# A change to a kernel

A Trainium2 kernel in Tile. Each change is traced through the code before it is run; then its result is given, and at the end why.

## The inputs

From the reference program:

~~~python
D_MODEL = 1024
BATCH = 1
SEQ = 512
DEPTH = 1
DEC_BATCH = 8
DEC_SEQ = 4
PAST_LEN = 1024
PAGE_SIZE = 128
A_HEADS = 8
A_HEAD_DIM = 64
A_WIDTH = A_HEADS * A_HEAD_DIM
B_HEADS = 4
B_KEY_DIM = 128
B_VAL_DIM = 128
B_KEY_WIDTH = B_HEADS * B_KEY_DIM
B_WIDTH = B_HEADS * B_VAL_DIM
MIX_WIDTH = A_WIDTH + B_WIDTH
PROJ_SPLITS = (A_WIDTH, A_WIDTH, A_WIDTH, B_KEY_WIDTH, B_KEY_WIDTH, B_WIDTH, B_WIDTH)
IN_WIDTH = 3 * A_WIDTH + 2 * B_KEY_WIDTH + 2 * B_WIDTH
MOBA_BLOCK = 256
MOBA_TOPK = 3
Q_CHUNK = 64
HG_CHUNK = 16
N_BUCKETS = 32
REL_MAX_DIST = 4096
D_FF = 2816
NORM_EPS = 1e-6
NEG_INF = -1e30
kernel_name = 'hymba_moba_hgrn2_macaron_step'
_drawn_inputs = setup_inputs
def setup_inputs(seed: int = 0) -> dict:
    key = jax.random.key(seed)
    ks = jax.random.split(key, 24)
    n_pages = PAST_LEN // PAGE_SIZE
    n_used = DEC_BATCH * n_pages
    n_phys = n_used + n_used // 4
    def nrm(k, shape, scale):
        return scale * jax.random.normal(k, shape, jnp.float32)
    def gain(k, shape):
        return 1.0 + 0.02 * jax.random.normal(k, shape, jnp.float32)
    page_table = jax.random.permutation(ks[5], n_phys)[:n_used].reshape(DEC_BATCH, n_pages).astype(jnp.int32)
    return {
        'x_prompt': nrm(ks[0], (BATCH, SEQ, D_MODEL), 1.0),
        'x_sample': nrm(ks[1], (DEC_BATCH, DEC_SEQ, D_MODEL), 1.0),
        'cache_k': nrm(ks[2], (DEPTH, n_phys, PAGE_SIZE, A_HEADS, A_HEAD_DIM), 1.0),
        'cache_v': nrm(ks[3], (DEPTH, n_phys, PAGE_SIZE, A_HEADS, A_HEAD_DIM), 1.0),
        'state_hgrn': nrm(ks[4], (DEPTH, DEC_BATCH, B_HEADS, B_KEY_DIM, B_VAL_DIM), 0.5),
        'page_table': page_table,
        'rel_bias_table': nrm(ks[6], (N_BUCKETS, A_HEADS), 0.5),
        'lb_logits': nrm(ks[7], (DEPTH + 1, B_KEY_WIDTH), 1.0),
        'ffn1_norm': gain(ks[8], (DEPTH, D_MODEL)),
        'ffn1_gate': nrm(ks[9], (DEPTH, D_MODEL, D_FF), D_MODEL ** -0.5),
        'ffn1_up': nrm(ks[10], (DEPTH, D_MODEL, D_FF), D_MODEL ** -0.5),
        'ffn1_down': nrm(ks[11], (DEPTH, D_FF, D_MODEL), D_FF ** -0.5),
        'mix_norm': gain(ks[12], (DEPTH, D_MODEL)),
        'w_in': nrm(ks[13], (DEPTH, D_MODEL, IN_WIDTH), D_MODEL ** -0.5),
        'q_norm': gain(ks[14], (DEPTH, A_HEAD_DIM)),
        'k_norm': gain(ks[15], (DEPTH, A_HEAD_DIM)),
        'hgrn_out_norm': gain(ks[16], (DEPTH, B_WIDTH)),
        'w_out': nrm(ks[17], (DEPTH, MIX_WIDTH, D_MODEL), MIX_WIDTH ** -0.5),
        'ffn2_norm': gain(ks[18], (DEPTH, D_MODEL)),
        'ffn2_gate': nrm(ks[19], (DEPTH, D_MODEL, D_FF), D_MODEL ** -0.5),
        'ffn2_up': nrm(ks[20], (DEPTH, D_MODEL, D_FF), D_MODEL ** -0.5),
        'ffn2_down': nrm(ks[21], (DEPTH, D_FF, D_MODEL), D_FF ** -0.5),
    }
def setup_inputs(seed=0):
    import zlib
    import numpy as np
    out = dict(_drawn_inputs(seed))
    spreads = {}
    factors = {'ffn1_norm': 6.325,
     'q_norm': 200.0,
     'k_norm': 26.833,
     'hgrn_out_norm': 159.987,
     'ffn2_norm': 26.22,
     'rel_bias_table': 57.36,
     'cache_k': 3.148,
     'cache_v': 3.152}
    for name, (base, spread) in spreads.items():
        noise = np.random.default_rng([zlib.crc32(name.encode()), seed]).standard_normal(out[name].shape)
        drawn = base * np.exp(spread * noise) if base else spread * noise
        out[name] = __import__('jax').numpy.asarray(drawn.astype(out[name].dtype))
    for name, factor in factors.items():
        out[name] = (out[name] * factor).astype(out[name].dtype)
    return out
~~~

## The kernel

This version passes the check below. Parts that the changes do not touch are left out, as marked.

~~~python
from contextlib import ExitStack
import numpy as np
import concourse.bacc as bacc
import concourse.bass as bass
import concourse.tile as tile
from concourse import mybir
from concourse.bass_utils import run_bass_kernel_spmd
F32 = mybir.dt.float32
F32R = mybir.dt.float32r
I32 = mybir.dt.int32
U8 = mybir.dt.uint8
AF = mybir.ActivationFunctionType
ALU = mybir.AluOpType
AX = mybir.AxisListType
PSUM = bass.MemoryType.PSUM
DRAM = bass.MemoryType.DRAM
D = 1024
KD = D // 128
SEQ = 512
DB = 8
DS = 4
NS = DB * DS
T = SEQ + NS
HT = T // 2
FF = 2816
NFF = FF // 128
FGROUPS = ((0, 8), (8, 8), (16, 6))
AW = 512
HEADS = 8
HD = 64
BH = 4
PAST = 1024
PAGE = 128
NPHYS = 80
EPS = 1e-6
NEG = -1e30
SCALE = HD ** -0.5
COLS = {"qa": 0, "ka": 512, "va": 1024, "qb": 1536, "fb": 2048, "ib": 2560, "gb": 3072}
BUCKET_STARTS = (16, 23, 32, 46, 64, 91, 128, 182, 256, 363, 512, 725, 1024)
RLEN = 1155
RTOP = 1027
RWIN = 639
MAGIC = 1597463007.0
NZ = 4
MANUAL = True
IN_ORDER = [(n, int(j)) for n, j in (x.split(":") for x in (
# ... lines 47 to 76 left out
class Engine:
    BASE = {"dve": 0.07, "act": 0.1, "pool": 0.15}
    ELEM = {"dve": 1.04e-3, "act": 0.83e-3, "pool": 2.0e-3}
    def __init__(self, order, part, real):
        self.order, self.part, self.real = order, part, real
    @staticmethod
    def tensors(args, kw):
        for x in list(args) + list(kw.values()):
            t = getattr(x, "tensor", x)
            if hasattr(t, "name") and hasattr(x, "shape"):
                yield t.name
    @staticmethod
    def free(ap):
        n = 1
        for d in ap.shape[1:]:
            n *= d
        return n
    def __getattr__(self, op):
        real = getattr(self.real, op)
        def call(*args, **kw):
            r = real(*args, **kw)
            names = list(self.tensors(args, kw))
            if op == "dma_start":
                self.order.dma(self.part, 4 * args[1].shape[0] * self.free(args[1]), names)
            elif op == "indirect_dma_start":
                self.order.dma(self.part, 4 * args[0].shape[0] * self.free(args[0]),
                               names + [args[3].ap.tensor.name], 1.0)
            else:
                self.order.spend(self.part, self.cost(op, args, kw), names, op)
            return r
# ... lines 107 to 120 left out
class Order:
    def __init__(self):
        self.free = dict.fromkeys(("pe", "dve", "act", "pool", "sp", "dma"), 0.0)
        self.written, self.touched, self.slots = {}, {}, {}
        self.t = 0.0
        self.count = 0
        self.chains = []
    def born(self, pool, tag, bufs, name):
        q = self.slots.setdefault((id(pool), tag), [])
        if len(q) == bufs:
            old = q.pop(0)
            self.written[name] = self.touched[name] = self.touched.get(old, 0.0)
        q.append(name)
    def start(self, part, names):
        s = self.free[part]
        for i, n in enumerate(names):
            t = self.touched.get(n, 0.0) if i == 0 else self.written.get(n, 0.0)
            s = max(s, t + 0.1)
        return s
# ... lines 140 to 157 left out
    def dma(self, part, size, names, cost=0.06):
        s = self.start(part, names)
        self.free[part] = s + cost
        e = max(self.free["dma"], s + cost + 1.5) + size / 330e3
        self.free["dma"] = e
        for n in names:
            self.touched[n] = max(e, self.touched.get(n, 0.0))
        self.written[names[0]] = e + 0.3
    def spawn(self, gen, prio=0):
        self.count += 1
        c = {"gen": gen, "ready": self.t, "prio": prio, "wait": None, "n": self.count}
        self.chains.append(c)
    def step(self, c):
        self.t = c["ready"]
        try:
            c["wait"] = next(c["gen"])
        except StopIteration:
            self.chains.remove(c)
        c["ready"] = self.t
    def run(self, backbone):
        wait, done = None, False
        def able(c):
            return c["wait"] is None or c["wait"]()
        while not done or self.chains:
            now = self.free["pe"]
            ready = [c for c in self.chains if able(c)]
            due = [c for c in ready if c["ready"] <= now]
            if due:
                self.step(min(due, key=lambda c: (c["prio"], c["n"])))
            elif not done and (wait is None or wait()):
                self.t = 0.0
                try:
# ... lines 190 to 192 left out
            else:
                assert ready, "every chain waits for another"
                c = min(ready, key=lambda c: c["ready"])
                self.free["pe"] = max(now, c["ready"])
                self.step(c)
class Core:
    def __init__(self, nc, order):
        self.tensor = Engine(order, "pe", nc.tensor)
        self.vector = Engine(order, "dve", nc.vector)
        self.scalar = Engine(order, "act", nc.scalar)
        self.gpsimd = Engine(order, "pool", nc.gpsimd)
        self.sync = Engine(order, "sp", nc.sync)
        self.allow_non_contiguous_dma = nc.allow_non_contiguous_dma
class Build:
    def __init__(self, tc, a, o, ctx):
        self.tc, self.a, self.o, self.ctx = tc, a, o, ctx
        self.order = Order()
        self.nc = Core(tc.nc, self.order)
        self.n = 0
    def tl(self, pool, shape, tag, dt=F32, bufs=1):
        self.n += 1
        t = pool.tile(list(shape), dt, name=f"{tag}_{self.n}", tag=tag, bufs=bufs)
        self.order.born(pool, tag, bufs, t.name)
        return t
    def mm2(self):
        return self.tl(self.ps, [128, 2, 512], "mm", bufs=2)
    def sm(self):
        return self.tl(self.ps, [128, 512], "sm", bufs=4)
    @staticmethod
    def halves(x):
        return x.rearrange("p (h t) -> p h t", h=2)
    @staticmethod
    def tiles(x):
        return x.rearrange("p (i c) -> p i c", i=4)
    def weight_blocks(self):
        a, out = self.a, []
        def block(m, r0, nk, c0):
            out.append((m[r0:r0 + 128 * nk, c0:c0 + 128], nk))
        def ffn(p):
            for g0, ng in FGROUPS:
                for f in range(g0, g0 + ng):
                    block(a[p + "_gate"][0], 0, KD, 128 * f)
                    block(a[p + "_up"][0], 0, KD, 128 * f)
                for m in range(KD):
                    block(a[p + "_down"][0], 128 * g0, ng, 128 * m)
        ffn("ffn1")
        for n, j in IN_ORDER:
            block(a["w_in"][0], 0, KD, COLS[n] + 128 * j)
        for m in range(KD):
            block(a["w_out"][0], 0, KD, 128 * m)
        ffn("ffn2")
        return out
    def w_dma(self):
        if self.w_loaded < len(self.blocks):
            src, nk = self.blocks[self.w_loaded]
            raw = self.tl(self.wp, [128, 8, 128], "raw", bufs=2)
            self.nc.sync.dma_start(raw[:, :nk], src.rearrange("(k p) m -> p k m", p=128))
            self.w_raw.append((raw, nk))
            self.w_loaded += 1
    def w_split(self):
        if self.w_raw:
            nc = self.nc
            raw, nk = self.w_raw.pop(0)
            hi = self.tl(self.wp, [128, 8, 128], "whi", F32R, bufs=2)
            lo = self.tl(self.wp, [128, 8, 128], "wlo", F32R, bufs=2)
            nc.scalar.copy(hi[:, :nk], raw[:, :nk])
            nc.vector.tensor_tensor(lo[:, :nk], raw[:, :nk], hi[:, :nk].bitcast(F32), op=ALU.subtract)
            self.w_ready.append((hi, lo))
    def weights_start(self):
        self.blocks = self.weight_blocks()
        self.w_loaded, self.w_raw, self.w_ready = 0, [], []
        self.w_dma()
        self.w_dma()
    def next_w(self):
        if not self.w_ready:
            self.w_split()
            self.w_dma()
        w = self.w_ready.pop(0)
        self.w_split()
        self.w_dma()
        return w
    def gemm(self, ps, x, nk):
        nc = self.nc
        hi, lo = self.next_w()
        for k in range(nk):
            xh, xl = x[k]
            for i, (ww, xx) in enumerate(((hi, xh), (hi, xl), (lo, xh))):
                for h in range(2):
                    nc.tensor.matmul(ps[:, h, :HT], ww[:, k], xx[:, h * HT:(h + 1) * HT],
                                     start=k == 0 and i == 0, stop=k == nk - 1 and i == 2)
            yield
    def split_x(self, src, k, scale):
        nc = self.nc
        hi = self.tl(self.xp, [128, T], f"xh{k}", F32R)
        lo = self.tl(self.xp, [128, T], f"xl{k}", F32R)
        if scale is None:
            nc.scalar.copy(hi, src)
            nc.vector.tensor_tensor(lo, src, hi.bitcast(F32), op=ALU.subtract)
        else:
            nc.scalar.activation(hi, src, AF.Identity, scale=scale)
            nc.vector.scalar_tensor_tensor(lo, src, scale, hi.bitcast(F32), op0=ALU.mult, op1=ALU.subtract)
        return hi, lo
    def rsqrt(self, src, scale, n, tag):
        nc = self.nc
        v = self.tl(self.sp, [128, n], "v_" + tag)
        nc.vector.tensor_scalar(v, src, scale, EPS, op0=ALU.mult, op1=ALU.add)
        yi = self.tl(self.sp, [128, n], "y_" + tag, I32, bufs=2)
        t = self.tl(self.sp, [128, n], "t_" + tag)
        nc.vector.tensor_scalar(yi, v.bitcast(I32), 1, None, op0=ALU.logical_shift_right)
        nc.vector.tensor_scalar(yi, yi, -1.0, MAGIC, op0=ALU.mult, op1=ALU.add)
        y = yi.bitcast(F32)
        for _ in range(3):
            nc.vector.tensor_tensor(t, y, y, op=ALU.mult)
            nc.vector.scalar_tensor_tensor(t, t, -0.5, v, op0=ALU.mult, op1=ALU.mult)
            nc.vector.scalar_tensor_tensor(y, t, 1.5, y, op0=ALU.add, op1=ALU.mult)
        return y
    TOK0 = (0, 128, 256, 384, T - 128)
    def norm_add(self, m, x):
        nc = self.nc
        if m == 0:
            self.sq = self.tl(self.sp, [128, T], "sqsum")
            nc.scalar.activation(self.sq, x, AF.Square)
        else:
            s = self.tl(self.sp, [128, T], "sq1", bufs=2)
            nc.scalar.activation(s, x, AF.Square)
            nc.gpsimd.tensor_tensor(self.sq, self.sq, s, op=ALU.add)
    def norm(self):
        nc = self.nc
        self.R = None
        yield
        pa, pb = self.sm(), self.sm()
        for i, t0 in enumerate(self.TOK0):
            p = pa[:, 128 * i:128 * i + 128] if i < 4 else pb[:, :128]
            nc.tensor.matmul(p, self.sq[:, t0:t0 + 128], self.ones, start=True, stop=True)
        v = self.tl(self.sp, [128, 5], "nv")
        nc.vector.tensor_copy(v[:, :4], self.tiles(pa)[:, :, 0])
        nc.vector.tensor_copy(v[:, 4:], pb[:, :1])
        r = self.rsqrt(v, 1.0 / D, 5, "n")
        yield
        pa, pb = self.sm(), self.sm()
        for i in range(5):
            p = pa[:, 128 * i:128 * i + 128] if i < 4 else pb[:, :128]
            nc.tensor.matmul(p, r[:, i:i + 1].to_broadcast([128, 128]), self.ident, start=True, stop=True)
        R = self.tl(self.sp, [128, T], "R")
        nc.vector.tensor_copy(R[:, :SEQ], pa)
        nc.scalar.copy(R[:, SEQ:], pb[:, 96:128])
        self.R = R
    def have_R(self):
        return self.R is not None
    def ffn(self, pool, x, xg, done, aside=None):
        nc = self.nc
        for g0, ng in FGROUPS:
            hs = []
            for f in range(g0, g0 + ng):
                pg = self.mm2()
                yield from self.gemm(pg, xg, KD)
                yield self.have_R
                t = self.tl(pool, [128, T], "t_g", bufs=2)
                nc.vector.tensor_tensor(self.halves(t), pg[:, :, :HT], self.halves(self.R), op=ALU.mult)
                s = self.tl(pool, [128, T], "t_s", bufs=2)
                nc.scalar.activation(s, t, AF.Silu)
                nc.vector.tensor_tensor(s, s, self.R, op=ALU.mult)
                pu = self.mm2()
                yield from self.gemm(pu, xg, KD)
                h = self.tl(pool, [128, T], "t_h", bufs=2)
                nc.vector.tensor_tensor(self.halves(h), pu[:, :, :HT], self.halves(s), op=ALU.mult)
                hi = self.tl(pool, [128, T], f"hh{f - g0}", F32R)
# ... lines 360 to 372 left out
    def setup(self):
        nc, a, ctx, tc = self.nc, self.a, self.ctx, self.tc
        self.cp = ctx.enter_context(tc.tile_pool(name="const", bufs=1))
        self.sp = ctx.enter_context(tc.tile_pool(name="small", bufs=1))
        self.wp = ctx.enter_context(tc.tile_pool(name="weights", bufs=1))
        self.xp = ctx.enter_context(tc.tile_pool(name="xg", bufs=1))
        self.ps = ctx.enter_context(tc.tile_pool(name="psum", bufs=1, space=PSUM))
        self.dp = ctx.enter_context(tc.tile_pool(name="scratch", bufs=1, space=DRAM))
        fc = self.cp.tile([128, 142], F32, name="fc")
        nc.sync.dma_start(fc, a["fconst"])
        self.ident = fc[:, :128]
# ... lines 384 to 386 left out
        self.ones = self.cp.tile([128, 128], F32, name="ones")
        nc.vector.memset(self.ones, 1.0)
        self.gains = self.cp.tile([128, 3, KD], F32, name="gains")
    def small_loads(self, rp):
        nc, a = self.nc, self.a
        self.lm = self.cp.tile([128, 7, 64], U8, name="lm")
        self.lmi = rp.tile([128, 7, 64], I32, name="lmi")
        nc.sync.dma_start(self.lmi, a["lmask"].rearrange("p (l c) -> p l c", l=7))
        with nc.allow_non_contiguous_dma(reason="small vectors laid over partitions"):
            self.qkg = self.cp.tile([128, 2], F32, name="qkg")
            for i, n in enumerate(("k_norm", "q_norm")):
                for h in range(2):
                    nc.sync.dma_start(self.qkg[64 * h:64 * h + 64, i:i + 1], a[n].rearrange("l d -> d l"))
            self.gkrow = self.cp.tile([128, 2, HD], F32, name="gkrow")
            for h in range(2):
                nc.sync.dma_start(self.gkrow[:, h], bass.AP(tensor=a["k_norm"].tensor, offset=a["k_norm"].offset,
                                                            ap=[[0, 128], [1, HD]]))
            self.hgain = self.cp.tile([128, BH], F32, name="hgain")
            nc.sync.dma_start(self.hgain, a["hgrn_out_norm"].rearrange("l (h v) -> v (l h)", h=BH))
            self.lbl = self.cp.tile([128, 2, BH], F32, name="lbl")
            for i in range(2):
                nc.sync.dma_start(self.lbl[:, i], a["lb_logits"][i].rearrange("(h k) -> k h", h=BH))
            self.pt = self.cp.tile([128, DB], I32, name="pt")
            for j in range(PAST // PAGE):
                src = a["page_table"]
                nc.sync.dma_start(self.pt[16 * j:16 * j + 16],
                                  bass.AP(tensor=src.tensor, offset=src.offset + j, ap=[[0, 16], [8, DB]]))
        self.ic = self.cp.tile([128, 5], I32, name="ic")
        nc.sync.dma_start(self.ic, a["iconst"])
        self.tab = rp.tile([33, HEADS], F32, name="tab")
        nc.vector.memset(self.tab[32:33], NEG)
        nc.sync.dma_start(self.tab[:32], a["rel_bias_table"])
        self.oh = rp.tile([33, RLEN], F32, name="oh")
        nc.sync.dma_start(self.oh, a["onehot"])
        self.rs = rp.tile([HEADS, RLEN], F32, name="rsb")
    def small_setup(self):
# ... lines 423 to 425 left out
        mx = self.cp.tile([128, BH], F32, name="lbmax")
# ... lines 427 to 429 left out
        nc.scalar.activation(lbl, lbl, AF.Exp)
        nc.vector.tensor_tensor(mx, lbl[:, 0], lbl[:, 1], op=ALU.add)
        nc.vector.reciprocal(mx, mx)
        fs = self.cp.tile([128, 3, BH], F32, name="fscale")
        nc.vector.scalar_tensor_tensor(fs[:, 0], lbl[:, 1], 0.5, mx, op0=ALU.mult, op1=ALU.mult)
        nc.vector.tensor_scalar(fs[:, 1], fs[:, 0], -1.0, 1.0, op0=ALU.mult, op1=ALU.add)
        nc.vector.tensor_scalar(fs[:, 2], fs[:, 0], -1.0, None, op0=ALU.mult)
        self.fs = fs
        self.idx = self.cp.tile([128, DB, 4], I32, name="idx")
        for q in range(4):
            nc.vector.scalar_tensor_tensor(self.idx[:, :, q], self.pt, 64.0,
                                           self.ic[:, q:q + 1].to_broadcast([128, DB]), op0=ALU.mult, op1=ALU.add)
        for c0 in range(0, RLEN, 512):
            n = min(512, RLEN - c0)
            p = self.sm()
            nc.tensor.matmul(p[:HEADS, :n], self.tab, self.oh[:, c0:c0 + n], start=True, stop=True)
            nc.vector.tensor_copy(self.rs[:, c0:c0 + n], p[:HEADS, :n])
        rd = self.dp.tile([HEADS, RLEN], F32, name="rbias")
        nc.sync.dma_start(rd, self.rs)
        self.rp = self.dp.tile([HEADS, 128, RWIN], F32, name="rprompt")
        nc.sync.dma_start(self.rp, bass.AP(tensor=rd.tensor, offset=rd.offset + RLEN - RWIN,
                                           ap=[[RLEN, HEADS], [0, 128], [1, RWIN]]))
        self.rq = self.dp.tile([HEADS, DS, RLEN], F32, name="rsample")
        nc.sync.dma_start(self.rq, bass.AP(tensor=rd.tensor, offset=rd.offset,
                                           ap=[[RLEN, HEADS], [0, DS], [1, RLEN]]))
    def load_x(self, p, x):
        nc, a = self.nc, self.a
        xs = []
        for i in range(4):
            t = p.tile([128, D], F32, name=f"xin{i}")
            nc.sync.dma_start(t, a["x_prompt"][0, 128 * i:128 * i + 128])
            xs.append(t)
        s = p.tile([NS, D], F32, name="xins")
        nc.sync.dma_start(s, a["x_sample"].rearrange("b t d -> (b t) d"))
        with nc.allow_non_contiguous_dma(reason="gains over partitions"):
            for i, n in enumerate(("ffn1_norm", "mix_norm", "ffn2_norm")):
                nc.scalar.dma_start(self.gains[:, i], a[n].rearrange("l (k p) -> p (l k)", p=128))
        self.weights_start()
        pss = self.sm()
        for k in range(KD):
            nc.tensor.transpose(pss[:, NS * k:NS * k + NS], s[:, 128 * k:128 * k + 128], self.ident[:NS, :NS])
        xg = []
        for k in range(KD):
            ps = self.sm()
            for i in range(4):
                nc.tensor.transpose(ps[:, 128 * i:128 * i + 128], xs[i][:, 128 * k:128 * k + 128], self.ident)
            nc.vector.tensor_copy(x[k][:, :SEQ], ps)
            nc.vector.tensor_copy(x[k][:, SEQ:], pss[:, NS * k:NS * k + NS])
            xg.append(self.split_x(x[k], k, self.gains[:, 0, k:k + 1]))
            self.norm_add(k, x[k])
        return xg
    def ffn1(self, xspill):
        nc = self.nc
        with self.tc.tile_pool(name="ffn1", bufs=1) as pool, self.tc.tile_pool(name="relb", bufs=1) as rp:
            x = [pool.tile([128, T], F32, name=f"x{k}") for k in range(KD)]
            with self.tc.tile_pool(name="xin", bufs=1) as p:
                xg = self.load_x(p, x)
            self.order.spawn(self.norm())
            self.R = None
            self.small_loads(rp)
            out = []
            def done(m):
                out.append(self.split_x(x[m], m, self.gains[:, 1, m:m + 1]))
                self.norm_add(m, x[m])
                nc.sync.dma_start(xspill[m], x[m])
            yield from self.ffn(pool, x, xg, done, self.small_setup)
        self.R = None
        self.order.spawn(self.norm())
        self.xg = out
    def project(self, pool, tag, scale=None, bufs=1):
        nc = self.nc
        ps = self.mm2()
        yield from self.gemm(ps, self.xg, KD)
        yield self.have_R
        z = self.tl(pool, [128, T], tag, bufs=bufs)
        if scale is None:
            nc.vector.tensor_tensor(self.halves(z), ps[:, :, :HT], self.halves(self.R), op=ALU.mult)
        else:
            nc.vector.scalar_tensor_tensor(self.halves(z), ps[:, :, :HT], scale, self.halves(self.R),
                                           op0=ALU.mult, op1=ALU.mult)
        return z
    def to_tokens(self, z, dst, dst_s, eng=None):
        nc = self.nc
        ps, p2 = self.sm(), self.sm()
        for i in range(4):
            nc.tensor.transpose(ps[:, 128 * i:128 * i + 128], z[:, 128 * i:128 * i + 128], self.ident)
        nc.tensor.transpose(p2[:NS, :128], z[:, SEQ:], self.ident)
        nc.scalar.copy(dst, self.tiles(ps))
        nc.vector.tensor_copy(dst_s, p2[:NS, :128])
    def pair_qk(self, j, zk, zq):
        nc, mp = self.nc, self.mp
        yield
        p1, p2, p3 = self.sm(), self.sm(), self.sm()
        for z, p in ((zk, p1), (zq, p2)):
            for i in range(4):
                nc.tensor.transpose(p[:, 128 * i:128 * i + 128], z[:, 128 * i:128 * i + 128], self.ident)
        nc.tensor.transpose(p3[:, :128], zk[:, T - 128:], self.ident)
        nc.tensor.transpose(p3[:, 128:256], zq[:, T - 128:], self.ident)
        ms = self.tl(self.sp, [128, 20], "ms_qk")
        for p, n, c in ((p1, 512, 0), (p3, 256, 16), (p2, 512, 8)):
            sq = self.tl(self.sp, [128, T], "sq1", bufs=2)
            nc.scalar.activation(sq[:, :n], p[:, :n], AF.Square)
            nc.vector.tensor_reduce(ms[:, c:c + n // HD], sq[:, :n].rearrange("p (c d) -> p c d", d=HD),
                                    axis=AX.X, op=ALU.add)
        kt = self.tl(mp, [128, 5, 128], "kt")
        nc.scalar.copy(kt[:, :4], self.tiles(p1))
        nc.scalar.copy(kt[:, 4], p3[:, :128])
        qn = self.tl(mp, [128, T], "qn", bufs=2)
        nc.scalar.activation(qn, zq, AF.Identity, scale=self.qkg[:, 1:2])
        r = self.rsqrt(ms, 1.0 / HD, 20, "qk")
        rq = self.tl(mp, [128, 8], "rq", bufs=2)
# ... lines 541 to 547 left out
        yield
        p1, p2, p3 = self.sm(), self.sm(), self.sm()
        for i in range(4):
            nc.tensor.transpose(p1[:, 128 * i:128 * i + 128], kt[:, i], self.ident)
# ... lines 552 to 556 left out
        nc.scalar.activation(kn, p1, AF.Identity, scale=self.qkg[:, 0:1])
# ... lines 558 to 571 left out
    def pair_v(self, j, z):
        nc, mp = self.nc, self.mp
        yield
        vt = self.tl(mp, [128, 4, 128], "vt", bufs=2)
        self.to_tokens(z, vt, self.vs[:, 128 * j:128 * j + 128])
        nc.sync.dma_start(self.o["v_prompt"][0, 0].rearrange("(i p) h d -> p i (h d)", p=128)
                          [:, :, 128 * j:128 * j + 128], vt)
        self.vts[j] = vt
        self.nv += 1
        self.z_free += 1
        if self.nv == 4:
            nc.sync.dma_start(self.o["v_sample"][0].rearrange("b t h d -> (b t) (h d)"), self.vs)
    def bias_load(self, j):
        for hh in range(2):
            B = self.tl(self.mp, [128, 512], f"bias{hh}", bufs=self.NBIAS)
            self.nc.sync.dma_start(B, bass.AP(tensor=self.rp.tensor,
                                              offset=self.rp.offset + (2 * j + hh) * 128 * RWIN + 127,
                                              ap=[[RWIN - 1, 128], [1, 512]]))
            self.bias[2 * j + hh] = B
# ... lines 591 to 630 left out
    def prompt_pair(self, j):
        yield lambda: self.nqk > j and self.nv > j and self.done_prompt >= j
        for i in range(4):
            self.order.spawn(self.prompt_tile(j, i), 1)
        yield lambda: self.ntile[j] == 4
        if j + self.NBIAS < 4:
            self.bias_load(j + self.NBIAS)
        self.done_prompt += 1
    def sample_setup(self):
        nc, mp = self.nc, self.mp
        self.KS = mp.tile([128, 4, NS], F32, name="KS")
        self.QB = mp.tile([128, DB * 32 + 24], F32, name="QB")
        nc.gpsimd.memset(self.QB, 0.0)
        self.vs = mp.tile([NS, 512], F32, name="vs")
        self.AS = mp.tile([128, 4, NS], F32, name="AS")
        sb = mp.tile([128, PAST + DS], F32, name="sbias")
        nat = self.tl(mp, [128, PAST + NS], "SC", bufs=2)
        nc.gpsimd.memset(nat, 0.0)
        for h in range(HEADS):
            r0 = 32 * (h // 2) + 4 * (h % 2)
            nc.sync.dma_start(nat[r0:r0 + 4, :PAST + DS],
                              bass.AP(tensor=self.rq.tensor, offset=self.rq.offset + h * DS * RLEN + 3,
                                      ap=[[RLEN - 1, DS], [1, PAST + DS]]))
        nc.gpsimd.tensor_copy(sb[:, :PAST].rearrange("p (i q) -> p i q", i=8),
                              nat[:, :PAST].rearrange("p (q i) -> p i q", i=8))
        nc.gpsimd.tensor_copy(sb[:, PAST:], nat[:, PAST:PAST + DS])
        self.sbias = sb
    def gather(self, src, b, q, tag, bufs):
        t = self.tl(self.mp, [128, 1024], tag, bufs=bufs)
        rows = src[0].rearrange("n (r s) h d -> (n r) (s h d)", s=2)
        self.nc.gpsimd.indirect_dma_start(t, None, rows,
                                          bass.IndirectOffsetOnAxis(ap=self.idx[:, b, q:q + 1], axis=0))
        return t.rearrange("p (s c) -> p s c", s=2)
    def load_k(self, b, q):
        self.kq[b, q] = self.gather(self.a["cache_k"], b, q, "K", self.NK)
    def load_v(self, b, q):
        self.vq[b, q] = self.gather(self.a["cache_v"], b, q, "V", self.NV)
    @staticmethod
    def ahead(b, q, n):
        x = 4 * b + q + n
        return (x // 4, x % 4) if x < 4 * DB else None
    def sample_scores(self, b):
        nc, mp = self.nc, self.mp
        SC = self.tl(mp, [128, PAST + NS], "SC", bufs=2)
        G = self.tl(mp, [128, 5, 4], "G", bufs=2)
        for q in range(4):
            K = self.kq.pop((b, q))
            KT = self.tl(mp, [128, 4, 2, 128], "KT", bufs=self.NKT)
# ... lines 679 to 691 left out
            S = self.sm()[:, :256]
# ... lines 693 to 706 left out
    def sample_rest(self, b):
        nc, mp = self.nc, self.mp
        SC, G = self.scored.pop(b)
# ... lines 710 to 728 left out
        PT = self.tl(mp, [128, 8 * 32 + 24], "PT")
        nc.gpsimd.memset(PT[:, 256:], 0.0)
        PO = self.tl(mp, [NS, 32 + 24], "PO")
# ... lines 732 to 739 left out
        ps = self.sm()
# ... lines 741 to 748 left out
        for q in range(4):
            V = self.vq.pop((b, q))
# ... lines 751 to 770 left out
        self.rest_done = b + 1
    def samples_scores(self):
        yield lambda: self.nqk == 4
        for b in range(DB):
            if b >= 2:
                yield lambda b=b: self.soft_done >= b - 1
            yield from self.sample_scores(b)
            yield
    def samples_rest(self):
        for b in range(DB):
            yield lambda b=b: b in self.scored and self.nv == 4
            yield from self.sample_rest(b)
            yield
    def hgrn_head(self, h, zf, zq, zi):
# ... lines 785 to 796 left out
        V = self.tl(mp, [128, 4, 128], "hV")
# ... lines 798 to 803 left out
        def lr(x, n, w):
            v = x[:, :n].rearrange("p (m two w) -> p m two w", two=2, w=w)
            return v[:, :, 0], v[:, :, 1]
        def prepare(lv):
            w = 1 << lv
            n = T if lv < 2 else SEQ
            if lv == 0:
                KH = k
            else:
                KH = self.tl(mp, [128, T], "hkh", bufs=2)
# ... lines 814 to 817 left out
            QH = self.tl(mp, [128, T // 2], "hqh", bufs=2)
# ... lines 819 to 826 left out
        at = self.tl(mp, [128, 4, 128], "at")
# ... lines 828 to 835 left out
        ps, p2 = self.sm(), self.sm()
# ... lines 837 to 844 left out
        for lv in range(9):
            w = 1 << lv
            KH, QH = hold
# ... lines 848 to 876 left out
            else:
                for i in range(2):
                    nc.tensor.matmul(ps[:, 256 * i:256 * i + 256], KH[:, 128 * i:128 * i + 128], QH[:, :256],
                                     start=True, stop=True)
                nc.scalar.copy(b256, ps.rearrange("p (i j c) -> p i j c", i=2, j=2))
            yield
        po, pos = self.sm(), self.sm()
        for g in range(2):
            for part in range(2):
                for c in range(4):
                    b = 4 * g + c
                    x, y = (qp, s0[g][:, c]) if part == 0 else (ats, Vs)
                    nc.tensor.matmul(pos[32 * c:32 * c + 32, 128 * g:128 * g + 128], x[:, DS * b:DS * b + 32], y,
                                     start=part == 0, stop=part == 1)
        oS = self.tl(mp, [128, 2, 128], "oS")
        nc.scalar.copy(oS, pos[:, :256].rearrange("p (g v) -> p g v", g=2))
        for i in range(4):
            terms = [(at[:, i], V[:, i])]
            if i % 2:
                terms.append((b128[:, i // 2], V[:, i - 1]))
            if i >= 2:
                terms += [(b256[:, s, i - 2], V[:, s]) for s in range(2)]
            for n, (aa, vv) in enumerate(terms):
                nc.tensor.matmul(po[:, 128 * i:128 * i + 128], aa, vv, start=n == 0, stop=n == len(terms) - 1)
        ot = self.tl(mp, [128, 4, 128], "ot")
        ms = self.tl(mp, [128, 6], "ms")
        sq = self.tl(self.sp, [128, T], "sq1", bufs=2)
        nc.scalar.copy(ot, self.tiles(po))
        for i in range(4):
            nc.scalar.activation(sq[:, 128 * i:128 * i + 128], ot[:, i], AF.Square, accum_out=ms[:, i:i + 1])
# ... lines 907 to 914 left out
        nc.vector.tensor_tensor(oS, oS, r[:, 4:, None].to_broadcast([128, 2, 128]), op=ALU.mult)
        pend = pre[:, SEQ:].rearrange("p (b t) -> p b t", b=DB)[:, :, 3:4]
        yield
        ps = self.sm()
        for i in range(4):
            nc.tensor.matmul(ps[:, :128], kt[:, i], V[:, i], start=i == 0, stop=i == 3)
        sf = self.tl(mp, [128, 128], "sf")
        nc.scalar.copy(sf, ps[:, :128])
        nc.sync.dma_start(self.o["state_prompt"][0, 0, h], sf)
        for g in range(2):
            vm = self.tl(mp, [NS, 4, 128], "hkt")
# ... lines 926 to 928 left out
            nc.gpsimd.tensor_tensor(s, s, pend[:, 4 * g:4 * g + 4].to_broadcast([128, 4, 128]), op=ALU.mult)
            yield
            if g == 0:
                p1, p2 = self.sm(), self.sm()
                for i in range(4):
                    nc.tensor.transpose(p1[:, 128 * i:128 * i + 128], ot[:, i], self.ident)
                for i in range(2):
                    nc.tensor.transpose(p2[:, 128 * i:128 * i + 128], oS[:, i], self.ident)
                gn, rec = self.hgain[:, h:h + 1], self.rec[h]
                rs = rec[:, SEQ:].rearrange("p (b t) -> p b t", b=DB)
                x = p2[:, :256].rearrange("p (b x) -> p b x", b=DB)[:, :, :DS]
                if h in self.rec_set:
                    nc.vector.scalar_tensor_tensor(rec[:, :SEQ], p1, gn, rec[:, :SEQ], op0=ALU.mult, op1=ALU.mult)
                    nc.vector.scalar_tensor_tensor(rs, x, gn, rs, op0=ALU.mult, op1=ALU.mult)
                else:
                    nc.scalar.activation(rec[:, :SEQ], p1, AF.Identity, scale=gn)
                    nc.vector.tensor_scalar(rs, x, gn, None, op0=ALU.mult)
                self.rec_set.add(h)
            ps = self.sm()
            nc.tensor.matmul(ps, kts, vm.rearrange("p b v -> p (b v)"), start=True, stop=True)
            nc.vector.tensor_tensor(s, s, ps.rearrange("p (b v) -> p b v", b=4), op=ALU.add)
            nc.sync.dma_start(self.o["state_sample"][0, 4 * g:4 * g + 4, h].rearrange("b k v -> k b v"), s)
        self.heads_done = h + 1
    def gate(self, j, z):
        nc = self.nc
        first = j not in self.rec_set
        t = self.rec[j] if first else self.tl(self.sp, [128, T], "sq1", bufs=2)
        nc.scalar.activation(t, z, AF.Tanh)
        nc.vector.scalar_tensor_tensor(t, t, 1.0, z, op0=ALU.add, op1=ALU.mult)
        if not first:
            nc.vector.tensor_tensor(self.rec[j], self.rec[j], t, op=ALU.mult)
        self.rec_set.add(j)
    def heads(self):
        for h in range(BH):
            yield lambda h=h: h in self.zs
            yield from self.hgrn_head(h, *self.zs.pop(h))
            yield
    NBIAS, NK, NV, NKT = 1, 2, 4, 1
    def mix(self):
        nc = self.nc
        with self.tc.tile_pool(name="mix", bufs=1) as mp:
            self.mp = mp
            self.attn = [mp.tile([128, T], F32, name=f"attn{j}") for j in range(4)]
            self.rec = [mp.tile([128, T], F32, name=f"rec{j}") for j in range(4)]
            self.pair, self.vts, self.bias, self.kq, self.vq = {}, {}, {}, {}, {}
            self.scored, self.zs = {}, {}
            self.ntile = [0] * 4
            self.nqk = self.nv = self.done_prompt = self.soft_done = self.rest_done = 0
            self.heads_done = 0
            self.rec_set = set()
            self.z_used, self.z_free = 0, 0
            self.sample_setup()
            for j in range(self.NBIAS):
                self.bias_load(j)
            spawn = self.order.spawn
            for j in range(4):
                spawn(self.prompt_pair(j), 1)
            for i in range(self.NK):
                self.load_k(i // 4, i % 4)
            for i in range(self.NV):
                self.load_v(i // 4, i % 4)
            spawn(self.heads(), 0)
            spawn(self.samples_rest(), 2)
            spawn(self.samples_scores(), 3)
            zp = {}
            for n, j in IN_ORDER:
                if n == "gb":
                    yield lambda: self.z_used - self.z_free < NZ
                    z = yield from self.project(mp, "z", 0.5, bufs=NZ)
                    self.z_used += 1
                    self.z_free += 1
                    self.gate(j, z)
                    continue
                if n in ("ka", "va"):
                    yield lambda j=j: j < 2 or self.done_prompt >= j - 1
                if n != "gb":
                    yield lambda: self.z_used - self.z_free < NZ
                z = yield from self.project(mp, "z", 0.5 if n in ("fb", "qb") else None, bufs=NZ)
                self.z_used += 1
                zp[n, j] = z
                if n == "qa":
                    c = self.order.spawn(self.pair_qk(j, zp["ka", j], z), 0)
                elif n == "va":
                    self.order.spawn(self.pair_v(j, z), 0)
                elif n == "ib":
                    self.zs[j] = (zp["fb", j], zp["qb", j], z)
            yield lambda: self.rest_done == DB and self.heads_done == BH and self.done_prompt == 4
            for j in range(4):
                nc.vector.tensor_copy(self.attn[j][:, SEQ:], self.AS[:, j])
            self.mixed = [self.split_x(self.attn[k] if k < 4 else self.rec[k - 4], k, None) for k in range(8)]
    def ffn2(self, xspill):
        nc = self.nc
        with self.tc.tile_pool(name="ffn2", bufs=1) as pool:
            x = [pool.tile([128, T], F32, name=f"y{k}") for k in range(KD)]
            for k in range(KD):
                nc.sync.dma_start(x[k], xspill[k])
            for m in range(KD):
                ps = self.mm2()
                yield from self.gemm(ps, self.mixed, KD)
                nc.vector.tensor_tensor(self.halves(x[m]), ps[:, :, :HT], self.halves(x[m]), op=ALU.add)
                self.norm_add(m, x[m])
            xg = [self.split_x(x[m], m, self.gains[:, 2, m:m + 1]) for m in range(KD)]
            self.R = None
            self.order.spawn(self.norm())
            out = self.o["y_prompt"][0].rearrange("(i p) d -> p i d", p=128)
            out_s = self.o["y_sample"].rearrange("b t d -> (b t) d")
            def store(m):
                yield
                y = self.tl(pool, [128, 4, 128], "yt", bufs=2)
                ys = self.tl(pool, [NS, 128], "ys", bufs=2)
                self.to_tokens(x[m], y, ys)
                nc.sync.dma_start(out[:, :, 128 * m:128 * m + 128], y)
                nc.sync.dma_start(out_s[:, 128 * m:128 * m + 128], ys)
                self.stored += 1
            self.stored = 0
            yield from self.ffn(pool, x, xg, lambda m: self.order.spawn(store(m)))
            yield lambda: self.stored == KD
    def run(self):
        self.setup()
        xspill = [self.dp.tile([128, T], F32, name=f"xs{k}") for k in range(KD)]
        def backbone():
            yield from self.ffn1(xspill)
            yield from self.mix()
            yield from self.ffn2(xspill)
        if MANUAL:
            with self.tc.manual_schedule():
                self.order.run(backbone())
        else:
            self.order.run(backbone())
OUTPUTS = {
    "y_prompt": (1, SEQ, D), "y_sample": (DB, DS, D),
    "k_prompt": (1, 1, SEQ, HEADS, HD), "v_prompt": (1, 1, SEQ, HEADS, HD),
    "state_prompt": (1, 1, BH, 128, 128),
    "k_sample": (1, DB, DS, HEADS, HD), "v_sample": (1, DB, DS, HEADS, HD),
    "state_sample": (1, DB, BH, 128, 128),
}
def kernel(**inputs):
# ... lines 1066 to 1069 left out
    a = {n: nc.dram_tensor(n, list(v.shape), mybir.dt.from_np(v.dtype), kind="ExternalInput").ap()
         for n, v in arrays.items()}
    o = {n: nc.dram_tensor(n, list(s), F32, kind="ExternalOutput").ap() for n, s in OUTPUTS.items()}
    with tile.TileContext(nc) as tc, ExitStack() as ctx:
        Build(tc, a, o, ctx).run()
    nc.finalize()
# ... lines 1076 to 1078 left out
~~~

## The check

Each version is built for the chip and then run in the instruction-level simulator with its race detector on. The run must end, and the outputs must be finite and agree with the reference within bounds. A version can fail by a data race, a semaphore race, a deadlock, NaN or inf, wrong values, a read of memory that it has not written, or a refusal by the build. The simulator fills memory that was never written with NaN and refuses most reads of bytes that still belong to an earlier tile. Tile gives a tile its slot at its first write; tiles of one tag take their slots in the order in which the code first writes them, while other ready work may be reordered; a deadlock over slots is found when the kernel is built.

## Change 1, to the kernel above

~~~diff
--- before.py
+++ after.py
@@ -263,28 +263,32 @@
         self.w_loaded, self.w_raw, self.w_ready = 0, [], []
         self.w_dma()
         self.w_dma()
-    def next_w(self):
+    def next_w(self, ahead=True):
         if not self.w_ready:
             self.w_split()
             self.w_dma()
         w = self.w_ready.pop(0)
-        self.w_split()
-        self.w_dma()
+        if ahead:
+            self.w_split()
+            self.w_dma()
         return w
-    def gemm(self, ps, x, nk):
-        nc = self.nc
-        hi, lo = self.next_w()
-        for k in range(nk):
-            xh, xl = x[k]
-            for i, (ww, xx) in enumerate(((hi, xh), (hi, xl), (lo, xh))):
-                for h in range(2):
-                    nc.tensor.matmul(ps[:, h, :HT], ww[:, k], xx[:, h * HT:(h + 1) * HT],
-                                     start=k == 0 and i == 0, stop=k == nk - 1 and i == 2)
+    def gemm_unit(self, ps, w, k, x, first, last):
+        nc = self.nc
+        (hi, lo), (xh, xl) = w, x
+        for i, (ww, xx) in enumerate(((hi, xh), (hi, xl), (lo, xh))):
+            for h in range(2):
+                nc.tensor.matmul(ps[:, h, :HT], ww[:, k], xx[:, h * HT:(h + 1) * HT],
+                                 start=first and i == 0, stop=last and i == 2)
+    def gemm(self, ps, x, nk, order=None):
+        w = self.next_w()
+        ks = order or range(nk)
+        for n, k in enumerate(ks):
+            self.gemm_unit(ps, w, k, x[k], n == 0, n == nk - 1)
             yield
-    def split_x(self, src, k, scale):
-        nc = self.nc
-        hi = self.tl(self.xp, [128, T], f"xh{k}", F32R)
-        lo = self.tl(self.xp, [128, T], f"xl{k}", F32R)
+    def split_x(self, src, k, scale, pool=None):
+        nc = self.nc
+        hi = self.tl(pool or self.xp, [128, T], f"xh{k}", F32R)
+        lo = self.tl(pool or self.xp, [128, T], f"xl{k}", F32R)
         if scale is None:
             nc.scalar.copy(hi, src)
             nc.vector.tensor_tensor(lo, src, hi.bitcast(F32), op=ALU.subtract)
@@ -454,28 +458,36 @@
                                            ap=[[RLEN, HEADS], [0, DS], [1, RLEN]]))
     def load_x(self, p, x):
         nc, a = self.nc, self.a
-        xs = []
-        for i in range(4):
-            t = p.tile([128, D], F32, name=f"xin{i}")
-            nc.sync.dma_start(t, a["x_prompt"][0, 128 * i:128 * i + 128])
-            xs.append(t)
+        gr = p.tile([3 * KD, 128], F32, name="grow")
+        for i, n in enumerate(("ffn1_norm", "mix_norm", "ffn2_norm")):
+            nc.scalar.dma_start(gr[KD * i:KD * i + KD], a[n].rearrange("l (k p) -> (l k) p", p=128))
         s = p.tile([NS, D], F32, name="xins")
-        nc.sync.dma_start(s, a["x_sample"].rearrange("b t d -> (b t) d"))
-        with nc.allow_non_contiguous_dma(reason="gains over partitions"):
-            for i, n in enumerate(("ffn1_norm", "mix_norm", "ffn2_norm")):
-                nc.scalar.dma_start(self.gains[:, i], a[n].rearrange("l (k p) -> p (l k)", p=128))
-        self.weights_start()
+        nc.scalar.dma_start(s, a["x_sample"].rearrange("b t d -> (b t) d"))
+        xin = p.tile([128, 4, D], F32, name="xin")
+        src = a["x_prompt"][0].rearrange("(i p) d -> p i d", p=128)
+        for c in range(0, D, 256):
+            nc.sync.dma_start(xin[:, :, c:c + 256], src[:, :, c:c + 256])
+            if c == 0:
+                self.weights_start()
+        g = self.sm()
+        nc.tensor.transpose(g[:, :3 * KD], gr, self.ident[:3 * KD, :3 * KD])
+        nc.vector.tensor_copy(self.gains.rearrange("p a k -> p (a k)"), g[:, :3 * KD])
         pss = self.sm()
         for k in range(KD):
             nc.tensor.transpose(pss[:, NS * k:NS * k + NS], s[:, 128 * k:128 * k + 128], self.ident[:NS, :NS])
+        for k in range(KD):
+            nc.scalar.copy(x[k][:, SEQ:], pss[:, NS * k:NS * k + NS])
         xg = []
         for k in range(KD):
             ps = self.sm()
             for i in range(4):
-                nc.tensor.transpose(ps[:, 128 * i:128 * i + 128], xs[i][:, 128 * k:128 * k + 128], self.ident)
-            nc.vector.tensor_copy(x[k][:, :SEQ], ps)
-            nc.vector.tensor_copy(x[k][:, SEQ:], pss[:, NS * k:NS * k + NS])
+                nc.tensor.transpose(ps[:, 128 * i:128 * i + 128], xin[:, i, 128 * k:128 * k + 128], self.ident)
+            if k % 2:
+                nc.vector.tensor_copy(x[k][:, :SEQ], ps)
+            else:
+                nc.scalar.copy(x[k][:, :SEQ], ps)
             xg.append(self.split_x(x[k], k, self.gains[:, 0, k:k + 1]))
+        for k in range(KD):
             self.norm_add(k, x[k])
         return xg
     def ffn1(self, xspill):
@@ -944,6 +956,7 @@
                     nc.scalar.activation(rec[:, :SEQ], p1, AF.Identity, scale=gn)
                     nc.vector.tensor_scalar(rs, x, gn, None, op0=ALU.mult)
                 self.rec_set.add(h)
+                self.recd.add(h)
             ps = self.sm()
             nc.tensor.matmul(ps, kts, vm.rearrange("p b v -> p (b v)"), start=True, stop=True)
             nc.vector.tensor_tensor(s, s, ps.rearrange("p (b v) -> p b v", b=4), op=ALU.add)
@@ -958,11 +971,19 @@
         if not first:
             nc.vector.tensor_tensor(self.rec[j], self.rec[j], t, op=ALU.mult)
         self.rec_set.add(j)
+        self.gated.add(j)
     def heads(self):
         for h in range(BH):
             yield lambda h=h: h in self.zs
             yield from self.hgrn_head(h, *self.zs.pop(h))
             yield
+    def split_mixed(self, parts):
+        nc = self.nc
+        for ready, k in parts:
+            yield ready
+            if k < 4:
+                nc.vector.tensor_copy(self.attn[k][:, SEQ:], self.AS[:, k])
+            self.mixed[k] = self.split_x(self.attn[k] if k < 4 else self.rec[k - 4], k, None)
     NBIAS, NK, NV, NKT = 1, 2, 4, 1
     def mix(self):
         nc = self.nc
@@ -975,7 +996,7 @@
             self.ntile = [0] * 4
             self.nqk = self.nv = self.done_prompt = self.soft_done = self.rest_done = 0
             self.heads_done = 0
-            self.rec_set = set()
+            self.rec_set, self.gated, self.recd = set(), set(), set()
             self.z_used, self.z_free = 0, 0
             self.sample_setup()
             for j in range(self.NBIAS):
@@ -1012,22 +1033,35 @@
                     self.order.spawn(self.pair_v(j, z), 0)
                 elif n == "ib":
                     self.zs[j] = (zp["fb", j], zp["qb", j], z)
-            yield lambda: self.rest_done == DB and self.heads_done == BH and self.done_prompt == 4
-            for j in range(4):
-                nc.vector.tensor_copy(self.attn[j][:, SEQ:], self.AS[:, j])
-            self.mixed = [self.split_x(self.attn[k] if k < 4 else self.rec[k - 4], k, None) for k in range(8)]
+            self.mixed = {}
+            parts = [(lambda h=h: h in self.gated and h in self.recd, 4 + h) for h in range(3)]
+            parts += [(lambda: self.rest_done == DB and self.done_prompt == 4, j) for j in range(4)]
+            parts += [(lambda: 3 in self.gated and 3 in self.recd, 7)]
+            self.order.spawn(self.split_mixed(parts), 1)
+            self.wo = [(m, self.mm2(), self.next_w(m == 0)) for m in range(2)]
+            for n, (_, k) in enumerate(parts):
+                yield lambda n=n: len(self.mixed) > n
+                for m, ps, w in self.wo:
+                    self.gemm_unit(ps, w, k, self.mixed[k], n == 0, n == 7)
+                    yield
+            yield lambda: self.heads_done == BH
+            self.mix_order = [k for _, k in parts]
     def ffn2(self, xspill):
         nc = self.nc
         with self.tc.tile_pool(name="ffn2", bufs=1) as pool:
             x = [pool.tile([128, T], F32, name=f"y{k}") for k in range(KD)]
             for k in range(KD):
                 nc.sync.dma_start(x[k], xspill[k])
+            xg = []
             for m in range(KD):
-                ps = self.mm2()
-                yield from self.gemm(ps, self.mixed, KD)
+                if m < 2:
+                    ps = self.wo[m][1]
+                else:
+                    ps = self.mm2()
+                    yield from self.gemm(ps, self.mixed, KD, self.mix_order)
                 nc.vector.tensor_tensor(self.halves(x[m]), ps[:, :, :HT], self.halves(x[m]), op=ALU.add)
+                xg.append(self.split_x(x[m], m, self.gains[:, 2, m:m + 1], pool))
                 self.norm_add(m, x[m])
-            xg = [self.split_x(x[m], m, self.gains[:, 2, m:m + 1]) for m in range(KD)]
             self.R = None
             self.order.spawn(self.norm())
             out = self.o["y_prompt"][0].rearrange("(i p) d -> p i d", p=128)
~~~

### Trace

1. The diff, in order.
 - `next_w(ahead)`: can skip the split and load ahead; touches tags `raw`, `whi`, `wlo` (2 bufs each).
 - `gemm_unit`/`gemm(order)`: matmuls per k; the start and stop flags come from position.
 - `split_x(pool)`: tags `xh{k}`, `xl{k}` can live in another pool.
 - `load_x`: gains arrive through `grow` [24,128] and a PE transpose; one `xin` [128,4,1024]; copies shared by ACT and DVE; `norm_add` in its own loop.
 - `recd`, `gated`: Python sets.
 - `split_mixed`: a chain that fills `self.mixed`.
 - `mix`: two output tiles `wo`, tag `mm`, are accumulated before the pool closes.
 - `ffn2`: uses `wo` for m=0,1, `mix_order` for the others, and splits into pool `ffn2`.

2. Gains. `a[n]` is [1,1024], viewed as [8,128]; the three DMAs fill `gr` rows 0-7, 8-15 and 16-23, all 24 rows. The transpose takes [24,128] with a [24,24] identity and writes g[p, 8i+k] = gain_i[128k+p]. `self.gains.rearrange("p a k -> p (a k)")` puts column 8i+k at [i,k], which is what `gains[:, 0, k:k+1]` reads. The copy precedes the first `split_x`. All 24 columns read were written.

3. `xin`. Trips c=0,256,512,768 cover the 1024 columns of each of 4 row groups. `xin[:, i, 128*k:...]` equals row group i, as `xs[i]` did. For k=0 columns 0-127 are read, for k=7 896-1023. `weights_start` runs once, at c==0, before any `next_w`. Its sync-queue position changes no bytes.

4. PSUM in `load_x`. Could `pss` hold up the four `sm` slots? The order is g, pss, then eight `ps`. g is read by its copy, and pss by the eight ACT copies emitted before the k loop, so both can be released before the third and fourth `ps`. Columns 32k to 32k+31 of pss are written for k=0..7, all within 256 fp32 of one 2 KiB bank. `x[k]` gets [:, SEQ:] and [:, :SEQ] before its split and before `norm_add`. ACT reading PSUM and writing fp32 to SBUF is legal.

5. `norm_add` after the loop: m=0 makes `sqsum`, m=1..7 add to it, and `norm` is spawned after `load_x` returns. The x values are not yet updated. The sum is unchanged.

6. Weight slots: are two live weights plus a look-ahead ever three? In steady state after a `next_w` one weight is in use, one is ready, two are raw. After the last projection, ready = {W0}. `next_w(True)` pops W0 and splits W1 into the slot of the last projection's weight, whose matmuls are already emitted; raw is back to 2. `next_w(False)` pops W1 and splits nothing. Both slots hold W0 and W1 while the k parts interleave. With `ahead` true there, W2 would wait for W0's later matmuls; the flag avoids it. In `ffn2` at m=2 ready is empty, so `w_split` makes W2 in W0's slot after all of W0's matmuls are emitted, then the regular path makes W3 in W1's. The block order W0, W1, W2... matches m.

7. Accumulation. For m=0, n=0 gives k=4 and start on i==0 for both halves; n=1..6 follow with k=5,6,0,1,2,3; n=7 gives k=7 with stop on i==2. Each half `ps[:, h, :272]` lies in its own 2 KiB bank, and the two `wo` tiles occupy four distinct banks. Does a matmul in an `sm` tile between the parts clear their bits? The Trainium skill's PSUM page says a first matmul clears only the bank containing its output, and `sm` tiles are other banks (4 + 4 = 8). Later parts add to the intended partial sums. In `gemm`, `n == nk - 1` is 7 for both the list and the range, so the FFN groups with ng=6 also stop correctly.

8. `mm` slots: `wo` holds both while `rest_done` and `done_prompt` are awaited. If another chain asked for `mm2` in that span, its first write would wait for `wo`, which waits for that chain. Printed chain lines (`pair_qk`, `to_tokens`, `sample_scores`, `sample_rest`, `hgrn_head`) take `sm`; the `mm2` calls printed are in `ffn`, `project`, `mix` and `ffn2`, all in the backbone. `prompt_tile` and parts of `sample_scores` and `sample_rest` are left out, so this is not fully settled. The printed code shows no such request.

9. Chain waits. The parts are h=0,1,2 (k=4,5,6), attention k=0..3, then k=7. `gated` is set by the backbone's `gate`, before `split_mixed` is spawned; `recd` by `hgrn_head` at g==0 after its write of `rec`. Whichever comes second multiplies, so both flags together mean a final `rec[h]`. The loop lambdas bind h. Attention waits for `rest_done == DB` and `done_prompt == 4`, covering `AS` and `attn` as the removed wait did. `heads` waits only on `zs`, filled earlier. The insertion order in `self.mixed` equals `parts`, so `len(self.mixed) > n` means key k exists. No cycle forms.

10. Do the `xh{k}` tiles overwrite `self.xg` too early? `split_mixed` is spawned after the last projection's gemm is emitted, so every reader of the old tile precedes the new write in the manual order. A dependency holds the write until they finish.

11. Closing the mix pool. The final `heads_done == BH` restores the third condition of the removed wait; the eight parts imply the other two. `mixed` lives in `xp` and the `wo` banks in `ps`, both outliving `mix`. `rec` and `attn` are read before the pool exits.

12. `ffn2`. For m=0 the add reads `wo[0]`, both halves 272 wide. The split in the loop would have destroyed `mixed` in `xp`, whose xh0 is read until m=7; passing `pool` puts it in fresh tiles. Space: new 16*2176 = 34816; y 17408; t_g/t_s/t_h 13056; hh and its lo partners about 34816; yt/ys 5120; together about 105 KB. Weights 24576, `xp` 34816, and small plus const near 15 KB give about 180 KB, well below 208 KiB. The split follows the add into `x[m]`, and x stays unchanged until the FFN's down products. `R` is reset before `norm` is spawned and nothing in the loop reads it.

13. Weighing. No fault follows from a printed line. The riskiest new access is holding both `mm` tiles and both weight slots across other chains' work; `next_w(m == 0)` closes the weight side, and the chains' use of `sm` closes the `mm` side as far as printed. The residual risk is an `mm2` call in the omitted attention lines, which would be a deadlock found at build. The forecast is a pass.

Verdict before the run: it passes the check (chance of passing: 86 in 100).

### Result

The version passed the check.

## Why change 1 passed

A near version deadlocked:

~~~text
DeadlockException: Deadlock detected!
Tile whi_1413_9408 (needed by I-9410, InstTensorCopy from kernel.py::97) is waiting for a slot of tag 'whi' of pool 'weights' (bufs=2); all of that tag's slots are held by whi_1392_9266, whi_1409_9401.
Tile raw_1415_9412 (needed by I-9413, InstDMACopy from kernel.py::97) is waiting for a slot of tag 'raw' of pool 'weights' (bufs=2); all of that tag's slots are held by raw_1394_9270, raw_1411_9405.
If the tiles on a line above must be live at the same time, raise bufs= for their tag or give some of them another tag.
  line 1106, in kernel: with tile.TileContext(nc) as tc, ExitStack() as ctx:
~~~

From that version to this one:

~~~diff
--- before.py
+++ after.py
@@ -264,11 +264,12 @@
         self.w_dma()
         self.w_dma()
-    def next_w(self):
+    def next_w(self, ahead=True):
         if not self.w_ready:
             self.w_split()
             self.w_dma()
         w = self.w_ready.pop(0)
-        self.w_split()
-        self.w_dma()
+        if ahead:
+            self.w_split()
+            self.w_dma()
         return w
     def gemm_unit(self, ps, w, k, x, first, last):
@@ -1038,5 +1039,5 @@
             parts += [(lambda: 3 in self.gated and 3 in self.recd, 7)]
             self.order.spawn(self.split_mixed(parts), 1)
-            self.wo = [(m, self.mm2(), self.next_w()) for m in range(2)]
+            self.wo = [(m, self.mm2(), self.next_w(m == 0)) for m in range(2)]
             for n, (_, k) in enumerate(parts):
                 yield lambda n=n: len(self.mixed) > n
~~~

The tightest place is `self.wo = [(m, self.mm2(), self.next_w(m == 0)) for m in range(2)]`. Both weights stay live while the eight parts of `mixed` arrive, and tags `whi`, `wlo` and `raw` have two slots each. `next_w(True)` returns the first weight and splits the second into the slot of the finished projection. `next_w(False)` returns the second and splits nothing, so the look-ahead stops with both slots legitimately held.

In the near version the second call also ran `self.w_split()`. The message shows `whi_1413_9408` waiting while `whi_1392_9266` and `whi_1409_9401` hold both slots, most likely the two `wo` weights. Their matmuls need `self.mixed[k]`, whose `nc.scalar.copy(hi, src)` is emitted later on ScalarE, behind the blocked weight copy. The Trainium skill's PSUM page calls the ScalarE queue strict FIFO, and the code asks for `manual_schedule`, so the cycle closes. The waiting `raw_1415_9412` follows, since the blocked split has not released its raw tile. The deciding rule, a slot freed only after its tile's last reader, is inferred from the message, which names the tiles that hold the slots. At m=2 of `ffn2`, `w_ready` is empty, and the next split comes after every matmul of the first `wo` weight.

The trace in hindsight. The forecast was right. Step 6 decided it: it counted two live weights against `bufs=2` and named the `ahead` flag as the guard. It stopped at the third weight waiting for later matmuls, without adding that those matmuls need ScalarE splits queued behind that very copy. One remark in step 12 is false: splitting into `xp` inside the loop would not have destroyed `mixed`. The new `xh0` would have waited for a slot whose tile is still read by matmuls emitted later, the same kind of deadlock over slots as in the near version. Step 7 gives a wrong reason for a right conclusion: `n == nk - 1` is 7 only for `nk` 8, and for the groups with `ng` 6 the last `n` is 5. Step 8 rested on left-out lines of `prompt_tile`, `sample_scores` and `sample_rest`; the pass settles for the build that nothing there deadlocks on tag `mm`. The "near 15 KB" of step 12 was an estimate, and the accepted build settles that the space fits. Behaviour on a chip was not run.

To carry over. When an accumulation is opened early and its weights are held while other chains produce its inputs, count the live tiles per tag against `bufs`, and check that no look-ahead allocation for which the held tiles leave no slot is emitted ahead of the work those held tiles wait for on the same in-order engine.
